# A change to a kernel

A Trainium2 kernel in raw Bass. Each change is traced through the code before it is run; then its result is given, and at the end why.

## The inputs

From the reference program:

~~~python
D_MODEL = 1024
BATCH = 1
SEQ = 2048
DEPTH = 1
GRID_W = 64
CTX_LEN = 256
ROPE_THETA = 10000.0
Q_BLOCK = 128
EPS = 1e-6
MLA_HEADS = 6
MLA_NOPE = 64
MLA_ROPE = 32
MLA_V = 64
MLA_Q_RANK = 256
MLA_KV_RANK = 128
GQA_HEADS = 6
GQA_KV_HEADS = 2
GQA_HEAD_DIM = 64
CONV_WIDTH = 256
D_FF = 4 * D_MODEL
MLA_OUT = MLA_HEADS * MLA_V
GQA_OUT = GQA_HEADS * GQA_HEAD_DIM
MIX_WIDTH = MLA_OUT + GQA_OUT + CONV_WIDTH
GQA_KV_W = GQA_KV_HEADS * GQA_HEAD_DIM
KV_COLS = MLA_KV_RANK + MLA_ROPE + 2 * GQA_KV_W
Q_COLS = MLA_Q_RANK + GQA_HEADS * GQA_HEAD_DIM
IN_COLS = KV_COLS + Q_COLS + 3 * CONV_WIDTH
ALPHA = (2.0 * DEPTH) ** 0.25
BETA = (8.0 * DEPTH) ** -0.25
N_MOD = 6
kernel_name = "hybrid_mla_gqa_shortconv_dit_trunk"
_drawn_inputs = setup_inputs
def setup_inputs(seed: int = 0) -> dict:
    key = jax.random.key(seed)
    ks = jax.random.split(key, 24)
    nrm = jax.random.normal
    f32 = jnp.float32
    d = D_MODEL
    return {
        "x": nrm(ks[0], (BATCH, SEQ, d), f32),
        "c": nrm(ks[1], (BATCH, d), f32),
        "ctx": nrm(ks[2], (BATCH, CTX_LEN, d), f32),
        "c_ctx": nrm(ks[3], (d,), f32),
        "w_ada": nrm(ks[4], (DEPTH, d, N_MOD * d), f32) * (0.5 * d ** -0.5),
        "b_ada": nrm(ks[5], (DEPTH, N_MOD * d), f32) * 0.01,
        "w_in": nrm(ks[6], (DEPTH, d, IN_COLS), f32) * d ** -0.5,
        "g_cq": 1.0 + 0.1 * nrm(ks[7], (DEPTH, MLA_Q_RANK), f32),
        "w_uq": nrm(ks[8], (DEPTH, MLA_Q_RANK, MLA_HEADS * (MLA_NOPE + MLA_ROPE)), f32) * MLA_Q_RANK ** -0.5,
        "g_ckv": 1.0 + 0.1 * nrm(ks[9], (DEPTH, MLA_KV_RANK), f32),
        "w_ukv": nrm(ks[10], (DEPTH, MLA_KV_RANK, MLA_HEADS * (MLA_NOPE + MLA_V)), f32) * MLA_KV_RANK ** -0.5,
        "g_qn": 1.0 + 0.1 * nrm(ks[11], (DEPTH, GQA_HEAD_DIM), f32),
        "g_kn": 1.0 + 0.1 * nrm(ks[12], (DEPTH, GQA_HEAD_DIM), f32),
        "w_conv": nrm(ks[13], (DEPTH, 3, CONV_WIDTH), f32) * 3.0 ** -0.5,
        "w_o": nrm(ks[14], (DEPTH, MIX_WIDTH, d), f32) * (BETA * MIX_WIDTH ** -0.5),
        "ln1_g": 1.0 + 0.1 * nrm(ks[15], (DEPTH, d), f32),
        "ln1_b": 0.02 * nrm(ks[16], (DEPTH, d), f32),
        "w_mlp1": nrm(ks[17], (DEPTH, d, D_FF), f32) * d ** -0.5,
        "w_mlp2": nrm(ks[18], (DEPTH, D_FF, d), f32) * (BETA * D_FF ** -0.5),
        "ln2_g": 1.0 + 0.1 * nrm(ks[19], (DEPTH, d), f32),
        "ln2_b": 0.02 * nrm(ks[20], (DEPTH, d), f32),
    }
def setup_inputs(seed=0):
    import zlib
    import numpy as np
    out = dict(_drawn_inputs(seed))
    spreads = {}
    factors = {'ctx': 8.0,
     'c_ctx': 8.0,
     'b_ada': 6.302,
     'g_cq': 8.0,
     'w_uq': 7.373,
     'g_ckv': 8.0,
     'g_qn': 8.0,
     'g_kn': 8.0,
     'ln1_b': 2.875,
     'ln2_b': 2.957}
    for name, (base, spread) in spreads.items():
        noise = np.random.default_rng([zlib.crc32(name.encode()), seed]).standard_normal(out[name].shape)
        drawn = base * np.exp(spread * noise) if base else spread * noise
        out[name] = __import__('jax').numpy.asarray(drawn.astype(out[name].dtype))
    for name, factor in factors.items():
        out[name] = (out[name] * factor).astype(out[name].dtype)
    return out
~~~

## The kernel

This version passes the check below. Parts that the changes do not touch are left out, as marked.

~~~python
from contextlib import ExitStack
import numpy as np
import concourse.bass as bass
from concourse import mybir
F32 = mybir.dt.float32
F32R = mybir.dt.float32r
ACT = mybir.ActivationFunctionType
ALU = mybir.AluOpType
AX = mybir.AxisListType
P = 128
D = 1024
T = 2048
# ... lines 13 to 22 left out
NOPE, ROPE = 64, 32
# ... lines 24 to 26 left out
FF = 4 * D
EPS = 1e-6
ALPHA = 2.0 ** 0.25
O_KPE, O_GV, O_CKV, O_GK, O_GQ, O_CQ, O_CH, O_CB, O_CC = 0, 32, 160, 288, 416, 800, 1056, 1312, 1568
# ... lines 31 to 43 left out
def stage_modulate(nc, g, a):
    with ExitStack() as ctx:
        sb = lambda n, s, d=F32: ctx.enter_context(nc.sbuf_tensor(n, s, d))
        sem = lambda n: early_semaphore(nc, g, n)
# ... lines 48 to 105 left out
        def _(dve):
            dve.wait_ge(e_done, 1)
            nc.vector.tensor_scalar(en[:, :], en[:, :], 1.0, None, ALU.add).then_inc(silu_step, 1)
# ... lines 109 to 121 left out
            nc.vector.tensor_tensor(g.mods[:, 0:16, :], ps[:, 0:32].rearrange("p (m c) -> p m c", c=2),
                                    g.b_ada[:, 0:16, None].to_broadcast([P, 16, 2]), ALU.add).then_inc(turn_step, 1)
            dve.wait_ge(turn_step, 3)
            nc.vector.tensor_scalar(g.mods[:, 8:16, :], g.mods[:, 8:16, :], 1.0, None, ALU.add).then_inc(turn_step, 1)
# ... lines 126 to 139 left out
def stage_project(nc, g, a):
    with ExitStack() as ctx:
# ... lines 142 to 144 left out
        sem = lambda n: early_semaphore(nc, g, "p_" + n)
# ... lines 146 to 313 left out
        def _(dve):
            nc.vector.memset(ss[:, :], 1.0).then_inc(normed, 1)
            dve.wait_ge(normed, 1)
            def split(n, c, pair):
                s, who = c % 2, 1 if c < CT else 0
                dve.wait_ge(x_in[s], pair * 16 + 16)
                for k in range(KD):
                    last = nc.vector.tensor_scalar(xt[s][:, k], xt[s][:, k], g.mods[:, 8 + k, who:who + 1],
                                                   g.mods[:, k, who:who + 1], ALU.mult, ALU.add)
                last.then_inc(modulated, 1)
            def work(n, c, is_x):
# ... lines 325 to 339 left out
                nc.vector.tensor_scalar(var[:, :], tmp[:, :], EPS, None, ALU.add).then_inc(var_set, 1)
# ... lines 341 to 344 left out
                link(nc.vector.tensor_scalar(tmp[:, :], tmp[:, :], -0.5, 1.5, ALU.mult, ALU.add))
# ... lines 346 to 381 left out
        def _(pool):
# ... lines 383 to 385 left out
            def work(n, c, is_x):
# ... lines 387 to 391 left out
                key = hs[:, O_KPE:O_KPE + ROPE].rearrange("p (f two) -> p f two", two=2)
                if not is_x:
                    nc.gpsimd.tensor_copy(kper[:, 0:16], key[:, :, 0])
                    nc.gpsimd.tensor_copy(kper[:, 16:32], key[:, :, 1]).then_inc(pool_done, 1)
# ... lines 396 to 398 left out
                nc.gpsimd.tensor_tensor(kpt[:, 0], key[:, :, 0], kcos, ALU.mult)
                nc.gpsimd.tensor_tensor(kpt[:, 1], key[:, :, 1], ksin, ALU.mult)
                nc.gpsimd.tensor_tensor(kpt[:, 2], key[:, :, 0], ksin, ALU.mult)
                nc.gpsimd.tensor_tensor(kpt[:, 3], key[:, :, 1], kcos, ALU.mult).then_inc(pool_step, 1)
                pool.wait_ge(pool_step, (n - CT) * 2 + 1)
                nc.gpsimd.tensor_tensor(kper[:, 0:16], kpt[:, 0], kpt[:, 1], ALU.subtract)
                nc.gpsimd.tensor_tensor(kper[:, 16:32], kpt[:, 2], kpt[:, 3], ALU.add)
# ... lines 406 to 414 left out
                nc.gpsimd.tensor_tensor(turned_pairs[:, :, :, 1], part(2), part(3), ALU.add).then_inc(pool_done, 1)
# ... lines 416 to 419 left out
        def _(pe):
            def split(n, c, pair):
                pass
            def work(n, c, is_x, half=None):
# ... lines 424 to 426 left out
                for b, (c0, cn) in enumerate(BANKS if is_x else BANKS[:1]):
                    if half is not None and b // 2 != half:
# ... lines 429 to 433 left out
                    for k in range(KD):
                        for lhs, rhs in ((u_hi, w_hi), (u_hi, w_lo), (u_lo, w_hi)):
                            mm = nc.tensor.matmul(main[:, b, 0:cn], lhs[s][:, k], rhs[:, k, c0:c0 + cn],
                                                  start=(k == 0 and rhs is w_hi and lhs is u_hi),
                                                  stop=(k == KD - 1 and lhs is u_lo))
# ... lines 439 to 471 left out
    sem = lambda n: g.expansion.enter_context(nc.semaphore("e_" + n))
# ... lines 473 to 475 left out
    for half, t in enumerate((g.ckv_hi, g.ckv_lo)):
        eng.dma_start(t[:, cols].bitcast(F32), g.ckv[half][:, cols]).then_inc(g.ckv_in[part], 16)
def load_cq(eng, g, b):
    for half, t in enumerate((g.cq_hi, g.cq_lo)):
        eng.dma_start(t[b][:, :, :].bitcast(F32), g.cq[half][:, :, b * QB:(b + 1) * QB].rearrange("c p t -> p c t")).then_inc(g.cq_in[b], 16)
def stage_expand(nc, g, a):
    with ExitStack() as ctx:
        sb = lambda n, s, d=F32: ctx.enter_context(nc.sbuf_tensor("e_" + n, s, d))
        ps = lambda n, s: ctx.enter_context(nc.psum_tensor("e_" + n, s, F32))
        sem = lambda n: ctx.enter_context(nc.semaphore("e_" + n))
# ... lines 486 to 511 left out
        PLACES = [(1, "v")] * VG + [(2, "v")] * VG + [(3, "ring")] * ITEMS + [(3, "end")] * ALONE
        assert len(PLACES) == len(MAX_ITEMS)
        maxima_at = lambda b, where, n: [PLACES.index((b, where)) + n] if (b, where) in PLACES else []
# ... lines 515 to 575 left out
        def _(dve):
# ... lines 577 to 587 left out
            for b in range(NQB):
# ... lines 589 to 602 left out
                nc.vector.tensor_tensor(ro[:, 1], rt[:, 2], rt[:, 3], ALU.add).then_inc(rope_set, 1)
# ... lines 604 to 671 left out
    for half, part in enumerate((slice(0, DH), slice(DH, P))):
# ... lines 673 to 683 left out
def open_slots(nc, g):
# ... lines 685 to 687 left out
    first, second = (g.low[:, 2048 * n:2048 * (n + 1)].rearrange("p (j n) -> p j n", j=4) for n in range(2))
    f = [front[:, n] for n in range(14)]
    g.slot_hi = f[0:4] + [first, f[9], f[10], f[8]]
    g.slot_lo = f[4:8] + [f[11], f[12], f[13], second]
    g.u = sb("stream", [P, 4, 512], F32)
    flat = lambda t: t.rearrange("p c n -> p (c n)")
    g.wo_hi, g.wo_lo = ([flat(t[k // 2][:, 2 * (k % 2):2 * (k % 2) + 2, :]) for k in range(KD)] for t in (g.slot_hi, g.slot_lo))
# ... lines 695 to 697 left out
    sem = lambda n: g.ctx.enter_context(nc.semaphore("o_" + n))
# ... lines 699 to 706 left out
        for half in range(2):
# ... lines 708 to 711 left out
def stage_attend(nc, g, a):
    with ExitStack() as ctx:
# ... lines 714 to 717 left out
        sem = lambda n: ctx.enter_context(nc.semaphore("a_" + n))
# ... lines 719 to 788 left out
        def _(sp):
# ... lines 790 to 829 left out
            for b in range(NSB):
# ... lines 831 to 840 left out
                if b - 1 in MOD_BLOCKS[:-1]:
                    n = MOD_BLOCKS.index(b - 1)
                    sp.wait_ge(ada_done, 2 * n + 1)
                    load_wa(n + 1)
                if b and part_in(b - 1) is not None:
# ... lines 846 to 864 left out
        steps_of = lambda b, steps, kt: sum(1 for s in steps if s <= kt)
# ... lines 866 to 870 left out
        def _(pool):
# ... lines 872 to 876 left out
            def conv(n, k):
# ... lines 878 to 893 left out
                elif k in (2, 4):
                    link(nc.gpsimd.tensor_tensor(cy[:, :], cy[:, :], ct[:, :], ALU.add))
# ... lines 896 to 904 left out
            for b in range(NSB):
                acc, n, part = acc_p[b % 2], 0, part_in(b)
                for j, kt in enumerate(POOL_STEPS):
# ... lines 908 to 917 left out
                    nc.gpsimd.tensor_tensor(acc[:, :], left[:, :], pf[(b * KT + kt) % NPF][:, :], ALU.add).then_inc(added_p, 1)
                    if part is not None and j in CONV:
# ... lines 920 to 923 left out
                nc.gpsimd.tensor_tensor(acc[:, :], acc[:, :], acc_d[b % 2][:, :], ALU.add).then_inc(added_p, 1)
# ... lines 925 to 965 left out
        def _(dve):
# ... lines 967 to 979 left out
            def den_add(b, kt):
                j = DVE_STEPS.index(kt)
# ... lines 982 to 992 left out
                nc.vector.tensor_tensor(acc[:, :], left[:, :], pf[(b * KT + kt) % NPF][:, :], ALU.add).then_inc(added_d, 1)
# ... lines 994 to 1009 left out
            for b in range(NSB):
                for kt in range(KT):
# ... lines 1012 to 1033 left out
                    if b in MOD_BLOCKS:
                        i = MOD_BLOCKS.index(b)
# ... lines 1036 to 1038 left out
                    if b in MOD_BLOCKS and kt == ADA_ADD:
                        dve.wait_ge(ada_done, 2 * i + 2)
                        m = slice(M0 + i * MT, M0 + (i + 1) * MT)
                        nc.vector.tensor_tensor(g.mods[:, m, :], t_ps[:, 0:2 * MT].rearrange("p (m c) -> p m c", c=2),
                                                g.b_ada[:, m, None].to_broadcast([P, MT, 2]), ALU.add).then_inc(ada_set, 1)
# ... lines 1044 to 1046 left out
            nc.vector.tensor_scalar(g.mods[:, 32:40, :], g.mods[:, 32:40, :], 1.0, None, ALU.add).then_inc(ada_set, 1)
        @block.tensor
        def _(pe):
# ... lines 1050 to 1107 left out
            def denominators(b):
                pe.wait_ge(added_p, NPA * (b + 1))
                need(pe, nrm_set, b)
                pe.wait_ge(ada_set, 2 * sum(1 for m in MOD_BLOCKS if m <= b))
# ... lines 1112 to 1127 left out
            for b in range(NSB):
                i = MOD_BLOCKS.index(b) if b in MOD_BLOCKS else None
                for kt in range(KT):
                    for half in range(2):
                        scores(b, kt, half, items_of(b, kt))
                    if i is not None and kt == ADA_TURN:
# ... lines 1134 to 1139 left out
                    if kt % BATCH == BATCH - 1:
# ... lines 1141 to 1144 left out
                        if i is not None and kt == ADA_BATCH:
# ... lines 1146 to 1159 left out
ORDER = (3, 5, 2, 4, 1, 7, 6)
LEFT = {1: ("11", "22", 1), 2: ("21", "22", 1), 3: ("11", None, 0), 4: ("22", None, 0), 5: ("11", "12", 1), 6: ("21", "11", -1), 7: ("12", "22", -1)}
RIGHT = {1: ("11", "22", 1), 2: ("11", None, 0), 3: ("12", "22", -1), 4: ("21", "11", -1), 5: ("22", None, 0), 6: ("11", "12", 1), 7: ("21", "22", 1)}
# ... lines 1163 to 1165 left out
SUMS = {side: [pos for pos, i in enumerate(ORDER) if table[i][1]] for side, table in (("left", LEFT), ("right", RIGHT))}
def slot_of(j):
    return (4 + j) % SLOTS
def plus(sign):
    return ALU.add if sign > 0 else ALU.subtract
def right_parts(u, i):
    quarter = {"11": u[0][:, 0:4], "21": u[0][:, 4:8], "12": u[1][:, 0:4], "22": u[1][:, 4:8]}
    first, second, sign = RIGHT[i]
    return quarter[first], quarter.get(second), sign
# ... lines 1175 to 1180 left out
def stage_mix(nc, g, a):
    with ExitStack() as ctx:
        sb = lambda n, s, d=F32: ctx.enter_context(nc.sbuf_tensor("o_" + n, s, d))
        ps = lambda n, s: ctx.enter_context(nc.psum_tensor("o_" + n, s, F32))
        sem = lambda n: ctx.enter_context(nc.semaphore("o_" + n))
        raw = lambda t: t.bitcast(F32)
        flat = lambda t: t.rearrange("p c n -> p (c n)")
        x, r, x1 = ([sb(f"{n}{i}", [P, D])[:, :] for i in range(2)] for n in ("x", "r", "x1"))
# ... lines 1189 to 1214 left out
        def target(p, pos):
            use, j = ring_use(p, pos), p % 4
            if use is None:
                return by_tile(g.slot_hi[slot_of(pos)][:, j, :]), by_tile(g.slot_lo[slot_of(pos)][:, j, :])
            return by_tile(ring_hi[use % RING]), by_tile(ring_lo[use % RING])
        def target_free(eng, p, pos):
            use = ring_use(p, pos)
            if use is not None:
                need(eng, uc_stored[use % RING], 32 * (use // RING))
        sums_before = lambda p, pos: len(SUMS["right"]) * p + SUMS["right"].index(pos)
        summed_lows = lambda k: NP * (k // len(SUMS["right"])) + SUMS["right"][k % len(SUMS["right"])] + 1
        @block.sync
        def _(sp):
# ... lines 1228 to 1232 left out
            def store_sums(p, poses):
                for pos in poses:
                    use = ring_use(p, pos)
                    if use is None:
# ... lines 1237 to 1244 left out
            def store_row(s):
                sp.wait_ge(x1_set, s + 1)
                sp.dma_start(g.x1[TILE[s] * P:(TILE[s] + 1) * P, :], x1[s % 2]).then_inc(x1_stored[s % 2], 16)
# ... lines 1248 to 1264 left out
        def _(act):
# ... lines 1266 to 1280 left out
            def highs(p):
                for pos, i in enumerate(ORDER):
                    first, second, sign = right_parts(u, i)
                    hi, lo = target(p, pos)
                    target_free(act, p, pos)
                    if second is None:
# ... lines 1287 to 1302 left out
        def _(dve):
# ... lines 1304 to 1307 left out
            nc.vector.tensor_tensor(u_cols[:, KD:2 * KD], u_cols[:, KD:2 * KD], g.mods[:, 24:32, 0], ALU.add).then_inc(cols_set, 1)
            def work(s):
# ... lines 1310 to 1319 left out
                nc.vector.scalar_tensor_tensor(out=at, in0=x[s % 2], scalar=ALPHA, in1=y[s % 2][:, :, :].rearrange("p b n -> p (b n)"), op0=ALU.mult, op1=ALU.add).then_inc(y_read, 1)
# ... lines 1321 to 1326 left out
                nc.vector.tensor_scalar(var[:, :], mv[:, 1:2], EPS, -0.5, ALU.add, ALU.mult).then_inc(var_set, 1)
# ... lines 1328 to 1330 left out
                link(nc.vector.scalar_tensor_tensor(out=rstd[:, :], in0=tmp[:, :], scalar=1.5, in1=rstd[:, :], op0=ALU.add, op1=ALU.mult))
# ... lines 1332 to 1336 left out
                nc.vector.tensor_tensor(x1[s % 2], at, ln_g, ALU.mult).then_inc(scaled, 1)
                dve.wait_ge(scaled, s + 1)
                nc.vector.tensor_tensor(x1[s % 2], x1[s % 2], ln_b, ALU.add).then_inc(x1_set, 1)
                assert seen[0] == STEPS, seen
            def lows(p):
                for pos, i in enumerate(ORDER):
                    first, second, sign = right_parts(u, i)
# ... lines 1344 to 1346 left out
                    if second is not None:
# ... lines 1348 to 1354 left out
        def _(pool):
            def sums(p):
                for pos in SUMS["right"]:
                    first, second, sign = right_parts(u, ORDER[pos])
# ... lines 1359 to 1362 left out
                    nc.gpsimd.tensor_tensor(total[k % SUM_RING], first, second, plus(sign)).then_inc(sum_set, 1)
# ... lines 1364 to 1385 left out
def stage_mlp(nc, g, a):
    g.banks.close()
    with ExitStack() as ctx:
        ps = lambda n, s: ctx.enter_context(nc.psum_tensor("f_" + n, s, F32))
        sem = lambda n: ctx.enter_context(nc.semaphore("f_" + n))
        raw = lambda t: t.bitcast(F32)
        flat = lambda t: t.rearrange("p c n -> p (c n)")
        sb = lambda n, s, d=F32: ctx.enter_context(nc.sbuf_tensor("f_" + n, s, d))
        slot_hi, slot_lo = g.slot_hi, g.slot_lo
        work, small = sb("work", [P, 12, 512]), g.cond_pad[:, :, :].rearrange("p k c -> p (k c)")[:, 0:144]
        with nc.sbuf_tensor("f_wx", [P, 2 * NP, 512], F32R) as wx:
            wx_hi, wx_lo = wx[:, 0:NP, :], wx[:, NP:2 * NP, :]
        NQ = FF // 2 // P
        PAIRS = 2 * NQ
        NS = len(SUMS["left"])
        bank = ps("bank", [P, 8, 512])
        unit = lambda k: work[:, k, :] if k < 12 else g.u[:, k - 12, :]
        total = [unit(e) for e in range(3)]
        h = [{c: unit(3 + 4 * i + k) for k, c in enumerate(("12", "21", "11", "22"))} for i in range(2)]
        hx = {pos: unit(11 + k) for k, pos in enumerate(SUMS["left"])}
        tail_u = stream_tiles(g)
        tail_total = unit(11)
        spare = (NP + 4) % SLOTS
        tail_hi, tail_lo = ([unit(7 + 2 * pos + part).bitcast(F32R) if pos < 2 else t[spare][:, (pos - 2) % 4, :] for pos in range(NP)]
                            for part, t in enumerate((slot_hi, slot_lo)))
        TAIL_SET = (0, 0, 1, 2, 2, 2, 2)
        OF_TURNED = {"11": "11", "12": "21", "21": "12", "22": "22"}
        ORDER2 = (2, 4, 3, 1, 6, 5, 7)
        PRODS = [(hf, i) for hf in range(2) for i in ORDER2]
# ... lines 1415 to 1421 stand in the diff
        y1 = [sb(f"y1{e}", [P, 2, 512])[:, :, :] for e in range(YN)]
        gate, ln_g, ln_b = (sb(n, [P, D])[:, :] for n in ("gate", "ln_g", "ln_b"))
        x1 = [sb(f"x1{e}", [P, 512])[:, :] for e in range(X1N)]
        yacc = [flat(work[:, 2 * t:2 * t + 2, :]) if t < 6 else flat(g.u[:, 2 * t - 12:2 * t - 10, :]) for t in range(8)]
        stats = small[:, 0:96].rearrange("p (t b s) -> p t b s", t=8, b=2)
        mv = small[:, 96:112].rearrange("p (t c) -> p t c", t=8)
        var, rstd, tiny = (small[:, 112 + 8 * k:120 + 8 * k] for k in range(3))
        w1_in = [sem(f"w1_in{i}") for i in range(2)]
        slot_in = [sem(f"slot_in{i}") for i in range(SLOTS)]
        sum_set, hi_set, lo_set, m_done = sem("sum_set"), sem("hi_set"), sem("lo_set"), sem("m_done")
        a_set, c_set, relu_set, h_set, x_set = (sem(n) for n in ("a_set", "c_set", "relu_set", "h_set", "x_set"))
        h_stored = [sem(f"h_stored{i}") for i in range(2)]
        tail_sum_set, tail_hi_set, tail_lo_set = sem("tail_sum_set"), sem("tail_hi_set"), sem("tail_lo_set")
        tail_stored = [sem(f"tail_stored{e}") for e in range(3)]
        x_in, y1_in, y2_in = ([sem(f"{n}{e}") for e in range(c)] for n, c in (("x_in", XN), ("y1_in", YN), ("y2_in", Y2N)))
# ... lines 1437 to 1442 stand in the diff
        block = ctx.enter_context(nc.Block())
        def w1_part(n, key):
            k, f = {"11": (0, 0), "12": (4, 0), "21": (0, P), "22": (4, P)}[key]
            return g.raw[:, n % 2, k:k + 4, f:f + P]
        sums_before = lambda n, pos: NS * n + SUMS["left"].index(pos)
        def stored(eng, n):
            if n >= 0:
                eng.wait_ge(h_stored[n % 2], 16 * NP * (n // 2 + 1))
        def total_free(eng, k):
            if k >= len(total):
                n, left = divmod(k - len(total), NS)
                eng.wait_ge(lo_set, NP * n + SUMS["left"][left] + 1)
        def slot_ready(eng, hf, pos):
            j = NP * hf + pos
            if j >= DIRECT:
                eng.wait_ge(slot_in[slot_of(j)], 32 * (2 if j >= SLOTS + DIRECT else 1))
        def tail_done(eng, which):
            for e in which:
                eng.wait_ge(tail_stored[e], 32 * TAIL_SET.count(e))
        def uc_load(eng, j):
            hf, pos = divmod(j, NP)
            for part, t in enumerate((slot_hi, slot_lo)):
                eng.dma_start(raw(t[slot_of(j)]), g.uc[hf, pos, part]).then_inc(slot_in[slot_of(j)], 16)
        DVE_ADDS = {2: (), 4: (("21", 1),), 3: (("22", 1),), 1: (("11", 1), ("22", 1)), 6: (("22", 1),), 5: (("12", 1), ("11", -1)), 7: (("11", 1),)}
        ACT_FIRST = {2: (("21", 1), ("22", -1)), 4: (("11", 1),), 3: (("12", 1),), 1: (), 6: (), 5: (), 7: ()}
        adds_before = lambda pr: 4 * sum(len(DVE_ADDS[i]) for _, i in PRODS[:pr])
        firsts_before = lambda pr: 4 * sum(len(ACT_FIRST[i]) for _, i in PRODS[:pr])
        quad = lambda key, tt: yacc[tt + (4 if key[0] == "2" else 0)][:, (512 if key[1] == "2" else 0):(1024 if key[1] == "2" else 512)]
        PRES = {4: ("21",), 6: ("22",), 5: ("12",), 7: ("11",)}
        PRE_ORDER = ("21", "22", "12", "11")
        FINISH = {6: range(4, 8), 7: range(0, 4)}
        LAST = len(PRODS) - 1
# ... lines 1475 to 1480 stand in the diff
            ready = EARLY
            for tau in range(NCH):
                for _ in range(2):
                    if ready <= tau + AHEAD and ready < NCH:
                        prep(ready)
                        ready += 1
                pr, k = tau // CH - 1, tau % CH
                if pr < 0:
                    continue
                hf, i = PRODS[pr]
                if k < 2:
                    for tt in (2 * k, 2 * k + 1):
                        evacuate(pr, tt)
                elif k < 4:
                    for key in PRES.get(i, ()):
                        for tt in (2 * k - 4, 2 * k - 3):
                            before_ln(hf, key, tt, pr)
                elif k < 6:
                    if i in FINISH:
                        finish(hf, FINISH[i], k - 4)
                    if pr == LAST - 1:
                        for tt in (2 * k - 8, 2 * k - 7):
                            before_last(tt)
            last()
        @block.sync
        def _(sp):
            for q in range(2):
# ... lines 1508 to 1514 left out
                        sp.dma_start(g.uc[1, pos, part][:, 3, :], raw(t[pos])).then_inc(tail_stored[TAIL_SET[pos]], 16)
            def load_w1(n):
                sp.wait_ge(sum_set, sums_before(n - 2, SUMS["left"][-1]) + 1)
                sp.wait_ge(lo_set, NP * (n - 2) + ORDER.index(4) + 1)
                sp.dma_start(g.raw[:, n % 2], a["w1"][n % NQ]).then_inc(w1_in[n % 2], 16)
            def stores(n):
                hf, q = divmod(n, NQ)
                for pos, i in enumerate(ORDER):
                    first, second, sign = LEFT[i]
                    if second is None:
                        sp.wait_ge(h_set, 4 * n + (3 if first == "11" else 4))
                    else:
                        sp.wait_ge(x_set, NS * n + SUMS["left"].index(pos) + 1)
                    sp.dma_start(g.hx[hf, i - 1][:, q, :], h[n % 2][OF_TURNED[first]] if second is None else hx[pos]).then_inc(h_stored[n % 2], 16)
            def chunk(cc):
                pr, c = divmod(cc, CH)
                hf, i = PRODS[pr]
                tile = slice(2 * c, 2 * c + 2)
                part = lambda key: a["w2"][int(key[0]) - 1, int(key[1]) - 1][:, tile, :]
                first, second, sign = RIGHT[i]
                if c == 0:
                    stored(sp, NQ * (hf + 1) - 2)
                    stored(sp, NQ * (hf + 1) - 1)
                if cc >= XN:
                    sp.wait_ge(clo, 2 * (cc - XN) + 1)
                else:
                    sp.wait_ge(sum_set, NS * PAIRS)
                    sp.wait_ge(lo_set, NP * (PAIRS - 1) + ORDER.index(4) + 1)
# ... lines 1543 to 1563 stand in the diff
            for n in range(PAIRS):
                if n + 2 < PAIRS:
                    load_w1(n + 2)
                if n == 0:
                    tail_stores()
                else:
                    stores(n - 1)
                if n == 1:
                    tail_done(sp, range(3))
                    uc_load(sp, NP)
            for cc in range(EARLY + 1):
                chunk(cc)
            stores(PAIRS - 1)
            loaded = 0
            ready = EARLY + 1
            for tau in range(NCH):
                if tau == 2:
                    sp.wait_ge(m_done, NP * PAIRS)
                    for row, name in ((ln_g, "ln2_g"), (ln_b, "ln2_b")):
                        sp.dma_start(row, a[name]).then_inc(rows_in, 16)
                    for k in range(X1N):
                        load_x1(k)
                    loaded = X1N
                for _ in range(2):
                    if ready <= tau + AHEAD + 1 and ready < NCH:
                        chunk(ready)
                        ready += 1
                pr, k = tau // CH - 1, tau % CH
# ... lines 1592 to 1597 stand in the diff
                            load_x1(loaded)
                            loaded += 1
                if k in (5, 6) and i in FINISH and not hf:
                    for t in FINISH[i][2 * (k - 5):2 * (k - 5) + 2]:
                        store_out(hf, t)
            for t in FINISH[6]:
                store_out(1, t)
            while loaded < len(PREFETCH):
                load_x1(loaded)
                loaded += 1
            for t in FINISH[7]:
                store_out(1, t)
            for done in out_stored:
                sp.wait_ge(done, 16 * 4)
            sp.wait_ge(last_stored, 16 * 8)
        @block.scalar
        def _(act):
            def high(n, pos):
                first, second, sign = LEFT[ORDER[pos]]
                if second is None:
                    act.wait_ge(w1_in[n % 2], 16 * (n // 2 + 1))
                else:
                    act.wait_ge(sum_set, sums_before(n, pos) + 1)
                if n:
                    act.wait_ge(m_done, NP * (n - 1) + pos + 1)
                out = wx_hi[:, pos, :]
                if second is None:
                    out, src = out.rearrange("p (k f) -> p k f", k=4), w1_part(n, first)
                else:
                    src = total[sums_before(n, pos) % 3]
                nc.scalar.activation(out, src, ACT.Copy).then_inc(hi_set, 1)
            def chunk_high(cc):
                pr, s, old = cc // CH, chunk_slot(cc), cc - SLOTS
                if cc == 0:
                    act.wait_ge(m_done, NP * NQ)
                elif old < 0:
                    act.wait_ge(m_done, NP * (PAIRS - 1) + cc)
                elif old % CH < CH - 1:
                    act.wait_ge(chunk_done, (CH - 1) * (old // CH) + old % CH + 1)
                else:
# ... lines 1638 to 1646 stand in the diff
            def prepare(n, pos):
                if n < PAIRS:
                    high(n, pos)
                elif pos in (4, 6):
                    chunk_high(pos // 2 - 2)
            def begin(n, key, pos, sign):
                act.wait_ge(m_done, NP * n + pos + 1)
                if n >= 2:
                    act.wait_ge(x_set, NS * (n - 1))
                    stored(act, n - 2)
                elif n == 1:
                    tail_done(act, (0,))
                nc.scalar.activation(h[n % 2][key], bank[:, (NP * n + pos) % 8, :], ACT.Copy, scale=sign).then_inc(a_set, 1)
            def square(n, key, k, ready):
                t = h[n % 2][key]
                act.wait_ge(c_set, 8 * n + ready)
                nc.scalar.activation(t, t, ACT.Relu).then_inc(relu_set, 1)
                act.wait_ge(relu_set, 4 * n + k)
                nc.scalar.activation(t, t, ACT.Square).then_inc(h_set, 1)
            def renew(n, pos):
                if n == NQ - 1 and 1 <= pos + 1 < NP:
                    j = NP + 1 + pos
                    act.wait_ge(m_done, NP * n + pos + 1)
                    if pos == 0:
                        tail_done(act, range(3))
                    uc_load(act, j)
            def tail(n, pos):
                if n:
                    return
                first, second, sign = right_parts(tail_u, ORDER[pos])
                if pos == 6:
                    tail_done(act, (1,))
                if second is not None:
                    act.wait_ge(tail_sum_set, SUMS["right"].index(pos) + 1)
# ... lines 1681 to 1718 left out
            def first(pr, tt):
                hf, i = PRODS[pr]
                for key, sign in ACT_FIRST[i]:
                    act.wait_ge(tt_done, 4 * pr + tt + 1)
                    if hf:
                        act.wait_ge(out_stored[int(key[0]) - 1], 16 * 4)
# ... lines 1725 to 1727 left out
                    nc.scalar.activation(quad(key, tt), bank[:, 4 * (pr % 2) + tt, :], ACT.Copy, scale=float(sign)).then_inc(first_set, 1)
# ... lines 1729 to 1732 left out
            def before_ln(hf, key, tt, pr):
                if key in ("22", "11") and tt == 3:
                    root(hf, FINISH[PRODS[pr][1]][0], 4)
# ... lines 1736 to 1740 left out
        def _(dve):
            def low(n, pos):
                first, second, sign = LEFT[ORDER[pos]]
                dve.wait_ge(hi_set, NP * n + pos + 1)
                hi, lo = wx_hi[:, pos, :], wx_lo[:, pos, :]
                if second is None:
# ... lines 1747 to 1751 left out
            def chunk_low(cc):
# ... lines 1753 to 1756 left out
                nc.vector.tensor_tensor(slot_lo[s][:, 2:4, :], y1[cc % YN], slot_hi[s][:, 2:4, :], ALU.subtract).then_inc(clo, 1)
# ... lines 1758 to 1762 left out
            def add(n, key, pos, sign, k, begun):
# ... lines 1764 to 1766 left out
                t = h[n % 2][key]
                nc.vector.tensor_tensor(t, t, bank[:, (NP * n + pos) % 8, :], plus(sign)).then_inc(c_set, 1)
            def sums_of_h(n):
# ... lines 1770 to 1774 left out
                for pos in SUMS["left"]:
                    first, second, sign = LEFT[ORDER[pos]]
                    t = h[n % 2]
                    nc.vector.tensor_tensor(hx[pos], t[OF_TURNED[first]], t[OF_TURNED[second]], plus(sign)).then_inc(x_set, 1)
            def tail(n, pos):
                if n:
                    return
                first, second, sign = right_parts(tail_u, ORDER[pos])
                dve.wait_ge(tail_hi_set, pos + 1)
                if second is not None:
# ... lines 1785 to 1788 left out
            for n in range(PAIRS):
                add(n, "12", 1, 1, 1, 3)
# ... lines 1791 to 1796 left out
                add(n, "22", 2, -1, 2, 4)
                prepare(n + 1, 2)
                tail(n, 2)
                add(n, "21", 3, 1, 3, 4)
                add(n, "11", 3, 1, 4, 4)
                prepare(n + 1, 3)
                tail(n, 3)
                add(n, "11", 4, 1, 5, 4)
                add(n, "22", 4, 1, 6, 4)
                prepare(n + 1, 4)
                tail(n, 4)
                add(n, "11", 5, 1, 7, 4)
                prepare(n + 1, 5)
                tail(n, 5)
                add(n, "22", 6, 1, 8, 4)
# ... lines 1812 to 1819 left out
            def evacuate(pr, tt):
                hf, i = PRODS[pr]
                for n, (key, sign) in enumerate(DVE_ADDS[i]):
# ... lines 1823 to 1825 left out
                    out = quad(key, tt)
                    nc.vector.tensor_tensor(out, out, bank[:, 4 * (pr % 2) + tt, :], plus(sign)).then_inc(add_set, 1)
            def before_ln(hf, key, tt, pr):
                k = pre_index(hf, key, tt)
                half, t = int(key[1]) - 1, tt + (4 if key[0] == "2" else 0)
                y = quad(key, tt)
                dve.wait_ge(add_set, adds_before(pr) + len(DVE_ADDS[PRODS[pr][1]]) * (tt + 1))
                residual(hf, key, tt)
                nc.vector.bn_stats(stats[:, t, half, :], y).then_inc(stat_set, 1)
                if key in ("22", "11") and tt == 3 and pr < LAST:
                    norms(hf, FINISH[PRODS[pr][1]][0], 4, k)
            def norms(hf, t0, n, k):
# ... lines 1838 to 1842 left out
                link(ins)
                if n == 1:
                    nc.vector.tensor_scalar(var[:, c], mv[:, c, 1], EPS, -0.5, ALU.add, ALU.mult).then_inc(var_set, 1)
                else:
                    nc.vector.tensor_scalar(var[:, c], mv[:, c, 1], EPS, None, ALU.add).then_inc(var_set, 1)
                dve.wait_ge(std_set, stat_index(hf, t0) + 1)
                link(nc.vector.reciprocal(rstd[:, c], rstd[:, c]))
                if n == 1:
                    link(nc.vector.scalar_tensor_tensor(out=tiny[:, c], in0=rstd[:, c], scalar=rstd[:, c], in1=var[:, c], op0=ALU.mult, op1=ALU.mult))
                    link(nc.vector.scalar_tensor_tensor(out=rstd[:, c], in0=tiny[:, c], scalar=1.5, in1=rstd[:, c], op0=ALU.add, op1=ALU.mult))
                    return
                link(nc.vector.tensor_tensor(tiny[:, c], rstd[:, c], rstd[:, c], ALU.mult))
                link(nc.vector.tensor_tensor(tiny[:, c], tiny[:, c], var[:, c], ALU.mult))
                link(nc.vector.tensor_scalar(tiny[:, c], tiny[:, c], -0.5, 1.5, ALU.mult, ALU.add))
                link(nc.vector.tensor_tensor(rstd[:, c], rstd[:, c], tiny[:, c], ALU.mult))
            def scale(hf, t):
                k = finish_index(hf, t)
                dve.wait_ge(rows_in, 32)
                nc.vector.scalar_tensor_tensor(out=yacc[t], in0=yacc[t], scalar=mv[:, t, 0:1], in1=ln_g, op0=ALU.subtract, op1=ALU.mult).then_inc(centred, 1)
                dve.wait_ge(centred, k + 1)
                nc.vector.scalar_tensor_tensor(out=yacc[t], in0=yacc[t], scalar=rstd[:, t:t + 1], in1=ln_b, op0=ALU.mult, op1=ALU.add).then_inc(scaled, 1)
            def finish(hf, tiles, k):
                for t in tiles[2 * k:2 * k + 2]:
                    scale(hf, t)
            def residual(hf, key, tt):
                k = pre_index(hf, key, tt)
                half = int(key[1]) - 1
                y = quad(key, tt)
# ... lines 1871 to 1878 stand in the diff
                residual(1, "11", tt)
            def last():
                for tt in range(4):
                    k, part = pre_index(1, "11", tt), y1[tt % YN][:, 0, :]
                    y = quad("11", tt)
                    dve.wait_ge(tt_done, 4 * LAST + tt + 1)
                    nc.vector.tensor_tensor(part, bank[:, 4 * (LAST % 2) + tt, :], gate[:, 0:512], ALU.mult).then_inc(last_mid, 1)
                    dve.wait_ge(last_mid, tt + 1)
                    nc.vector.tensor_tensor(y, y, part, ALU.add).then_inc(add_set, 1)
                    dve.wait_ge(add_set, adds_before(LAST) + tt + 1)
                    nc.vector.bn_stats(stats[:, tt, 0, :], y).then_inc(stat_set, 1)
                    norms(1, tt, 1, k)
                    scale(1, tt)
            steps(chunk_low, evacuate, before_ln, finish, last, before_last)
        @block.gpsimd
        def _(pool):
            def sums(n, pos):
                first, second, sign = LEFT[ORDER[pos]]
                pool.wait_ge(w1_in[n % 2], 16 * (n // 2 + 1))
                j = sums_before(n, pos)
                total_free(pool, j)
                out = total[j % 3].rearrange("p (k f) -> p k f", k=4)
# ... lines 1901 to 1907 stand in the diff
                pool.wait_ge(y2_in[k % Y2N], 16 * (k // Y2N + 1))
                nc.gpsimd.tensor_tensor(y1[cc % YN], y1[cc % YN], y2[k % Y2N], plus(sign)).then_inc(y_sum, 1)
            def prepare(n, pos):
                if n == PAIRS:
                    if pos in (4, 6):
                        chunk_sum(pos // 2 - 2)
                elif pos in SUMS["left"]:
                    sums(n, pos)
            def tail(n, pos):
                if n or pos not in SUMS["right"]:
                    return
                first, second, sign = right_parts(tail_u, ORDER[pos])
                k = SUMS["right"].index(pos)
                if k:
                    pool.wait_ge(tail_lo_set, SUMS["right"][k - 1] + 1)
                nc.gpsimd.tensor_tensor(by_tile(tail_total), first, second, plus(sign)).then_inc(tail_sum_set, 1)
            for pos in SUMS["left"]:
                sums(0, pos)
            for n in range(PAIRS):
                for pos in range(NP):
                    prepare(n + 1, pos)
                    tail(n, pos)
            steps(chunk_sum, lambda *_: None, lambda *_: None, lambda *_: None, lambda: None)
        @block.tensor
        def _(pe):
            for n in range(PAIRS):
                hf, q = divmod(n, NQ)
                for pos in range(NP):
# ... lines 1936 to 1958 left out
            for pr in range(LAST):
# ... lines 1960 to 1964 left out
                for c in range(CH):
                    cc = pr * CH + c
                    pe.wait_ge(clo, 2 * cc + 2)
                    for f in range(2):
                        for tt in range(4):
                            if c == 0 and f == 0 and pr >= 2:
                                old = pr - 2
                                n_add, n_first = len(DVE_ADDS[PRODS[old][1]]), len(ACT_FIRST[PRODS[old][1]])
# ... lines 1973 to 1976 left out
                            mm = two(pr, tt, chunk_slot(cc), f, c == 0 and f == 0, c == CH - 1 and f == 1)
                            if c == CH - 1 and f == 1:
                                mm.then_inc(tt_done, 1)
                    if c < CH - 1:
                        mm.then_inc(chunk_done, 1)
            for c in range(TOGETHER):
                cc = LAST * CH + c
                pe.wait_ge(clo, 2 * cc + 2)
                for f in range(2):
                    for tt in range(4):
                        if c == 0 and f == 0:
                            pe.wait_ge(add_set, adds_before(LAST - 2) + len(DVE_ADDS[PRODS[LAST - 2][1]]) * (tt + 1))
                        two(LAST, tt, chunk_slot(cc), f, c == 0 and f == 0, False)
            for tt in range(4):
                for c in range(TOGETHER, CH):
                    cc = LAST * CH + c
                    pe.wait_ge(clo, 2 * cc + 2)
                    for f in range(2):
                        mm = two(LAST, tt, chunk_slot(cc), f, False, c == CH - 1 and f == 1)
                mm.then_inc(tt_done, 1)
def make_shared(nc, ctx, a):
    g = Shared()
    g.early = []
    sb = lambda n, s, d=F32: ctx.enter_context(nc.sbuf_tensor(n, s, d))
    g.ident, g.minus_ident_r = sb("ident", [P, P]), sb("minus_ident_r", [P, P], F32R)
    g.ones = sb("ones_f", [P, P])
    g.cond = sb("cond_silu", [P, KD * 2])
    g.cond_pad, g.sel = sb("cond_pad", [P, KD, 32]), sb("row_sel", [P, 2])
    g.b_ada = sb("b_ada_c", [P, 48])
    g.mods = sb("mods", [P, 48, 2])
    g.gcol = sb("gcol", [P, 9])
    g.low = sb("low", [P, 4096], F32R)
    two = lambda t: t.rearrange("p (k c) -> p k c", k=2)
    g.uq_hi, g.uq_lo, g.ukv_hi, g.ukv_lo = two(g.low[:, 0:1280]), two(g.low[:, 1280:2560]), g.low[:, 2560:3328], g.low[:, 3328:4096]
    dram = lambda n, s: nc.dram_tensor(n, s, F32, kind="Internal").ap()
    g.ckv = dram("s_ckv", [2, P, KEYS])
    g.cq = dram("s_cq", [2, 2, P, T])
    g.kg = dram("s_kg", [2, HKV * DH, KEYS])
    g.kpe = dram("s_kpe", [2, ROPE, KEYS])
    g.vg = dram("s_vg", [HKV, P, KT, DH])
    g.qg = dram("s_qg", [2, HG * DH, T])
    g.conv_p, g.conv_b = dram("s_conv_p", [2, P, T]), dram("s_conv_b", [2, P, T])
    g.qn, g.qr = dram("s_qn", [2, HM * NOPE, T]), dram("s_qr", [2, 2, HM * 16, T])
    g.kn = dram("s_kn", [2, HM * NOPE, KEYS])
    g.vm = dram("s_vm", [HM, P, KT, DH])
    g.mix = dram("s_mix", [2, TT, P, KD, P])
# ... lines 2023 to 2028 stand in the diff
    with ExitStack() as ctx:
        g = make_shared(nc, ctx, a)
        g.ctx, g.banks = ctx, ctx.enter_context(ExitStack())
        g.w_in = ctx.enter_context(ExitStack())
        g.w_hi, g.w_lo = (g.w_in.enter_context(nc.sbuf_tensor(f"win_{part}", [P, KD, NCOL], F32R)) for part in ("hi", "lo"))
        g.xt = [g.w_in.enter_context(nc.sbuf_tensor(f"xt{i}", [P, KD, P], F32)) for i in range(2)]
        for stage in stages or STAGES:
            stage(nc, g, a)
def rope_tables():
    t = np.arange(T)
    row, col = (t // 64).astype(np.float32), (t % 64).astype(np.float32)
    out = []
    for dim in (DH, ROPE):
        n = dim // 4
        inv = (np.float32(10000.0) ** (-np.arange(n, dtype=np.float32) / np.float32(n))).astype(np.float32)
        ang = np.concatenate([row[:, None] * inv, col[:, None] * inv], axis=-1)
        out += [np.cos(ang).astype(np.float32), np.sin(ang).astype(np.float32)]
    return out
def lay_out(x, c, ctx, c_ctx, w_ada, b_ada, w_in, g_cq, w_uq, g_ckv, w_ukv, g_qn, g_kn,
            w_conv, w_o, ln1_g, ln1_b, w_mlp1, w_mlp2, ln2_g, ln2_b):
    f = lambda t: np.ascontiguousarray(t)
    tiles = lambda t: f(t.reshape(-1, P, KD, P).transpose(0, 3, 2, 1))
    rep = lambda row: f(np.broadcast_to(row, (P, row.size)))
    cg, sg, cr, sr = rope_tables()
    w = w_in[0]
    kv, q = 416, 640
    cols = [w[:, 128:160], w[:, 288:416], w[:, 0:128], w[:, 160:288], w[:, kv + 256:kv + q], w[:, kv:kv + 256], w[:, kv + q:]]
    uq, ukv, pad = w_uq[0].reshape(QR, HM, QK), w_ukv[0].reshape(KVR, HM, 2 * DH), np.zeros((QR, 32), np.float32)
    out = {
# ... lines 2058 to 2069 left out
        "w1": f(w_mlp1[0].reshape(KD, P, 2, FF // 2 // P, P).transpose(3, 1, 0, 2, 4).reshape(FF // 2 // P, P, KD, 2 * P)),
        "w2": f(w_mlp2[0].reshape(2, FF // 2 // P, P, 2, 512).transpose(0, 3, 2, 1, 4)),
# ... lines 2072 to 2086 left out
~~~

## The check

Each version is built for the chip and then run in the instruction-level simulator with its race detector on. The run must end, and the outputs must be finite and agree with the reference within bounds. A version can fail by a data race, a semaphore race, a deadlock, NaN or inf, wrong values, a read of memory that it has not written, or a refusal by the build. The simulator fills memory that was never written with NaN and refuses most reads of bytes that still belong to an earlier tile. The race detector takes semaphore waits and drains, with what follows from them, as order. Queue order serves between TensorE's matmuls and transposes, except in the row-tile case below; on another engine it does not order a compute instruction's write after an earlier compute instruction's read, whatever the distance. It also counts as data races, when nothing orders them, two engines on one PSUM bank and 32-partition quadrant, reads included; two matmuls from different row tiles of one tiling mode into one bank and quadrant; and two Pool instructions in which different Q7 cores both read or both write the same 16 partitions, the cores being counted from each operand's start partition. A wait on an engine's compute instruction covers its earlier compute instructions. Most reads of SBUF or PSUM bytes last written under another tensor's name are refused, padding included.

## Change 1, to the kernel above

~~~diff
--- before.py
+++ after.py
@@ -1415,7 +1415,8 @@
         CH = NQ // 2
         NCH = len(PRODS) * CH
         chunk_slot = lambda cc: (2 + cc) % SLOTS
-        chunk_sums = [cc for cc in range(NCH) if RIGHT[PRODS[cc // CH][1]][1]]
+        kept = lambda cc: PRODS[cc // CH][1] == 7
+        chunk_sums = [cc for cc in range(NCH) if RIGHT[PRODS[cc // CH][1]][1] and not (kept(cc) and PRODS[cc // CH][0])]
         XN, YN, Y2N, X1N = 2, 3, 2, 2
         x_raw = [g.raw_rows[:, e, :].rearrange("p (c n) -> p c n", c=2) for e in range(XN)]
         y2 = [g.raw_rows[:, XN + e, :].rearrange("p (c n) -> p c n", c=2) for e in range(Y2N)]
@@ -1437,6 +1438,7 @@
         y_sum, chi, clo, chunk_done, tt_done = (sem(n) for n in ("y_sum", "chi", "clo", "chunk_done", "tt_done"))
         first_set, add_set, gate_step, rows_in = sem("first_set"), sem("add_set"), sem("gate_step"), sem("rows_in")
         x1_in = [sem(f"x1_in{e}") for e in range(X1N)]
+        y_kept, last_rows_in = sem("y_kept"), [sem(f"last_rows_in{e}") for e in range(Y2N)]
         mid, pre_set, stat_set, step, var_set, std_set, last_mid, centred, scaled, last_stored = (sem(n) for n in (
             "mid", "pre_set", "stat_set", "step", "var_set", "std_set", "last_mid", "centred", "scaled", "last_stored"))
         out_stored = [sem(f"out_stored{half}") for half in (1, 2)]
@@ -1475,6 +1477,8 @@
         pre_index = lambda hf, key, tt: 16 * hf + 4 * PRE_ORDER.index(key) + tt
         finish_index = lambda hf, t: 8 * hf + (t - 4 if t >= 4 else t + 4)
         stat_index = lambda hf, t: 2 * hf + (0 if t >= 4 else 1 + (t if hf else 0))
+        in_rows = lambda hf, key, tt: hf == 1 and key[0] == "1" and tt < Y2N
+        PREFETCH = [(hf, key, tt) for hf in range(2) for key in PRE_ORDER for tt in range(4) if not in_rows(hf, key, tt)]
         AHEAD, EARLY = 5, 2
         TOGETHER = 3
         def steps(prep, evacuate, before_ln, finish, last, before_last=lambda tt: None):
@@ -1543,21 +1547,30 @@
                 sp.dma_start(x_raw[cc % XN], g.hx[hf, i - 1][:, tile, :]).then_inc(x_in[cc % XN], 16)
                 if cc >= YN:
                     sp.wait_ge(clo, 2 * (cc - YN) + 2)
+                    if kept(cc - YN) and not PRODS[(cc - YN) // CH][0]:
+                        sp.wait_ge(y_kept, 16 * ((cc - YN) % CH + 1))
                 else:
                     sp.wait_ge(m_done, NP * (PAIRS - 1) + 2 * cc + 2)
+                if kept(cc) and hf:
+                    sp.wait_ge(y_kept, 16 * CH)
+                    sp.dma_start(y1[cc % YN], g.y7[:, tile, :]).then_inc(y1_in[cc % YN], 16)
+                    return
                 sp.dma_start(y1[cc % YN], part(first)).then_inc(y1_in[cc % YN], 16)
                 if second is not None:
                     k = chunk_sums.index(cc)
                     if k >= Y2N:
                         sp.wait_ge(y_sum, k - Y2N + 1)
                     sp.dma_start(y2[k % Y2N], part(second)).then_inc(y2_in[k % Y2N], 16)
-            PREFETCH = [(hf, key, tt) for hf in range(2) for key in PRE_ORDER for tt in range(4)]
             def load_x1(k):
                 hf, key, tt = PREFETCH[k]
                 if k >= X1N:
-                    sp.wait_ge(pre_set, k - X1N + 1)
+                    sp.wait_ge(pre_set, pre_index(*PREFETCH[k - X1N]) + 1)
                 t, half = tt + (4 if key[0] == "2" else 0), int(key[1]) - 1
                 sp.dma_start(x1[k % X1N], g.x1[hf * 1024 + t * P:hf * 1024 + (t + 1) * P, half * 512:(half + 1) * 512]).then_inc(x1_in[k % X1N], 16)
+            def load_last_rows():
+                sp.wait_ge(y_sum, len(chunk_sums))
+                for t in range(Y2N):
+                    sp.dma_start(flat(y2[t]), g.x1[1024 + t * P:1024 + (t + 1) * P, :]).then_inc(last_rows_in[t], 16)
             def store_out(hf, t):
                 sp.wait_ge(scaled, finish_index(hf, t) + 1)
                 sp.dma_start(a["out"][0, hf * 1024 + t * P:hf * 1024 + (t + 1) * P, :], yacc[t]).then_inc(last_stored if hf else out_stored[t // 4], 16)
@@ -1592,6 +1605,8 @@
                 if pr < 0:
                     continue
                 hf, i = PRODS[pr]
+                if pr == LAST - 2 and k == 0:
+                    load_last_rows()
                 if k in (3, 4) and i in PRES:
                     for _ in range(2):
                         if loaded < len(PREFETCH):
@@ -1638,9 +1653,11 @@
                     act.wait_ge(tt_done, 4 * (old // CH + 1))
                 act.wait_ge(x_in[cc % XN], 16 * (cc // XN + 1))
                 nc.scalar.activation(slot_hi[s][:, 0:2, :], x_raw[cc % XN], ACT.Copy).then_inc(chi, 1)
-                if RIGHT[PRODS[pr][1]][1]:
+                if cc in chunk_sums:
                     n = chunk_sums.index(cc)
                     act.wait_ge(y_sum, n + 1)
+                    if kept(cc):
+                        act.dma_start(g.y7[:, 2 * (cc % CH):2 * (cc % CH) + 2, :], y1[cc % YN]).then_inc(y_kept, 16)
                 else:
                     act.wait_ge(y1_in[cc % YN], 16 * (cc // YN + 1))
                 nc.scalar.activation(slot_hi[s][:, 2:4, :], y1[cc % YN], ACT.Copy).then_inc(chi, 1)
@@ -1871,8 +1888,14 @@
                 dve.wait_ge(gate_step, 2)
                 nc.vector.tensor_tensor(y, y, gate[:, half * 512:(half + 1) * 512], ALU.mult).then_inc(mid, 1)
                 dve.wait_ge(mid, k + 1)
-                dve.wait_ge(x1_in[k % X1N], 16 * (k // X1N + 1))
-                nc.vector.scalar_tensor_tensor(out=y, in0=x1[k % X1N], scalar=ALPHA, in1=y, op0=ALU.mult, op1=ALU.add).then_inc(pre_set, 1)
+                if in_rows(hf, key, tt):
+                    dve.wait_ge(last_rows_in[tt], 16)
+                    x_tile = flat(y2[tt])[:, half * 512:(half + 1) * 512]
+                else:
+                    n = PREFETCH.index((hf, key, tt))
+                    dve.wait_ge(x1_in[n % X1N], 16 * (n // X1N + 1))
+                    x_tile = x1[n % X1N]
+                nc.vector.scalar_tensor_tensor(out=y, in0=x_tile, scalar=ALPHA, in1=y, op0=ALU.mult, op1=ALU.add).then_inc(pre_set, 1)
                 dve.wait_ge(pre_set, k + 1)
             def before_last(tt):
                 dve.wait_ge(add_set, adds_before(LAST))
@@ -1901,7 +1924,7 @@
                 nc.gpsimd.tensor_tensor(out, w1_part(n, first), w1_part(n, second), plus(sign)).then_inc(sum_set, 1)
             def chunk_sum(cc):
                 first, second, sign = RIGHT[PRODS[cc // CH][1]]
-                if second is None:
+                if cc not in chunk_sums:
                     return
                 k = chunk_sums.index(cc)
                 pool.wait_ge(y1_in[cc % YN], 16 * (cc // YN + 1))
@@ -2023,6 +2046,7 @@
     g.x1 = dram("s_x1", [T, D])
     g.uc = dram("s_uc", [2, NP, 2, P, 4, 512])
     g.hx = dram("s_hx", [2, NP, P, FF // 2 // P, 512])
+    g.y7 = dram("s_y7", [P, FF // 2 // P, 512])
     return g
 STAGES = [stage_modulate, stage_project, stage_expand, stage_attend, stage_mix, stage_mlp]
 def build(nc, a, stages=None):
~~~

### Trace

1. Hunks in diff order.
 - `kept`, `chunk_sums`: with NQ = 16, CH = 8 and 14 products, NCH = 112. Product 7 is pr 6 (cc 48..55) and pr 13 (cc 104..111); the latter leaves `chunk_sums`.
 - New semaphores `y_kept` (one) and `last_rows_in` (two).
 - `in_rows` and a shorter `PREFETCH`, moved up.
 - SP `chunk`: an extra wait on `y_kept` before y1 reuse, and a reload of `g.y7` in half 1. `load_x1` has a new wait index. `load_last_rows` fills the y2 buffers from `g.x1`.
 - SP loop: `load_last_rows` is called at pr 11, k 0 (tau 96).
 - ACT `chunk_high`: tests `cc in chunk_sums`, and issues a DMA of y1 to `g.y7` with `.then_inc(y_kept, 16)`.
 - DVE `residual`: reads x from y2 or x1.
 - Pool `chunk_sum`: skips chunks outside `chunk_sums`.
 - New DRAM tensor `g.y7`, [P, 16, 512].

2. Is the value kept in half 0 the one needed in half 1? `part` reads `a["w2"][...][:, tile, :]`, with no hf in it. RIGHT[7] is `("21", "22", 1)`, so the sum for tile c is the same in both halves. cc 48 stores tiles 0:2 and cc 104 reloads tiles 0:2. Values and shapes [P, 2, 512] agree.

3. Sum counts. RIGHT has a second term for products 1, 3, 4, 6 and 7: 40 chunks in half 0 and 32 in half 1, so 72. Pool, ACT and SP all index through `chunk_sums`, so `y_sum` n+1 still matches the n-th Pool add. The last summed chunk is cc 95 (product 6, pr 11). For cc 104..111 Pool returns, SP issues one `y1_in[cc % YN]` and returns, and ACT takes the else branch, `16 * (cc // YN + 1)`. Each cc still adds exactly 16 to its y1 slot, so the counts hold.

4. The y2 reuse. `load_last_rows` waits for `y_sum` 72, and Pool is the only printed reader of y2 before that reload, so both buffers are free. Could SP block there? At tau 96 SP has issued chunks up to 102, and Pool's sum 95 belongs to its tau 90. Its loads went out long before. DVE first reads these rows at pr 12, k 2 (tau 106), after `last_rows_in[tt]` reaches 16; each row has its own semaphore. The bytes are 1024 floats wide, matching a full row of `g.x1`. No cycle appears.

5. Prefetch. 28 entries remain. Entries 24, 25 are (1,"12",2..3) and 26, 27 are (1,"11",2..3). Loads 22..25 go out at pr 11, and 26, 27 at pr 12, k 3. Entry 26 waits on `pre_index(1,"12",2) + 1` = 16+8+2+1 = 27, met by DVE's residual at k 3, which uses entry 24, loaded earlier. Entry 27 waits for 28, likewise. `before_last` needs entries 26, 27 at k 5, after SP's k 3. Does the parity match? DVE uses `PREFETCH.index`, the same number SP used, so slots and counts match. The middle case, entry 18 at pr 8, waits for pre_index of entry 16, 17; in half 0 the formula equals the old one.

6. The y1 store. ACT runs `act.wait_ge(y_sum, n + 1)` and then the DMA from `y1[cc % YN]`. The Pool write is thus finished before the read. DVE and ACT only read y1 alongside it. The next writer of slot cc % 3 is SP's load for cc + 3, guarded by `clo` and by `sp.wait_ge(y_kept, 16 * ((cc - YN) % CH + 1))`. Can SP's wait be a deadlock? cc 51 is loaded at SP's tau 45, while ACT issues store 48 at its tau 43 and needs only loads up to 48. It ends.

7. Does that wait identify the store it is for? By hand:
 - cc 51: SP waits for `y_kept` 16, meant for store 48 out of y1[0].
 - ACT, after store 48, runs the copy to `slot_hi`, then cc 49: slot wait, `x_in`, `y_sum`, then store 49 out of y1[1], and afterwards store 50 out of y1[2]. No line on ACT waits on `y_kept`.
 - Loads 49 and 50 precede SP's wait for cc 51, so stores 49 and 50 do not depend on that wait passing.
 
 So stores 48, 49 and 50 can be in flight together, all adding 16 to one semaphore. Would issue order from ACT save it? The Trainium skill's DMA page says completion is not FIFO per issuing engine, and that two in-flight DMAs sharing one semaphore let a lower threshold pass on the later DMA's increments; it asks for one semaphore per in-flight slot. The threshold 16 can be met by store 49's increments, or by a mix.

8. Does another wait at cc 51 close it? `clo` 2*48+2 = 98 covers DVE's subtract on chunk 48, which follows `chi`. `chi` comes from the ACT activation, and a DMA queued before it on ACT is not completed by that. Nothing printed waits for store 48 alone. The same holds at cc 52 (threshold 32, with stores 49..51 possible) and in the middle, cc 54 (threshold 64). By the last, cc 58 (threshold 128), all eight stores must be complete, which is sound. The reload wait `16 * CH` is likewise a full total.

9. Contrast inside the kernel: `y1_in`, `x_in`, `x1_in` and `w1_in` are arrays by slot, and `tail_stored` is awaited only at totals of its set. `y_kept` is the one semaphore here awaited at intermediate values with several DMAs outstanding.

10. Remaining places. The `g.y7` read is ordered by the full total 128. `last()` writes y1 as scratch after half 1, where no store reads y1. The ACT-issued plain DMA from SBUF to DRAM is legal, and SBUF does not grow.

11. Forecast. The intermediate waits on `y_kept` at cc 51 to 57 can be met by increments of different, unordered stores. That holds from the program's structure, not from a rare timing. The consequence would be SP overwriting y1[0] while store 48 still reads it, a data race behind the same fault; the ambiguous semaphore is met first. Everything else closed, so a semaphore race is expected.

Verdict before the run: it fails with a semaphore race (chance of passing: 19 in 100).

### Result

The version failed with a semaphore race.

~~~text
SemaphoreRace: SP (I-17935) waits for semaphore $241 f_y_kept >= 16, which can be met by Activation (I-20363) (incremented it to 16) and also by Activation (I-20371) (incremented it to 32): on hardware the wait may pass after either.
~~~

## Trying a fix

Step 7 found this: SP's wait `f_y_kept >= 16` is the one for cc 51; the two Activation increments, to 16 and 32, are two of ACT's unordered stores. Each store must start only after its predecessor's completion; one ACT wait supplies that without another semaphore.

~~~diff
--- before.py
+++ after.py
@@ -1658,4 +1658,6 @@
                     act.wait_ge(y_sum, n + 1)
                     if kept(cc):
+                        if cc % CH:
+                            act.wait_ge(y_kept, 16 * (cc % CH))
                         act.dma_start(g.y7[:, 2 * (cc % CH):2 * (cc % CH) + 2, :], y1[cc % YN]).then_inc(y_kept, 16)
                 else:
~~~

Store 49 now starts after `y_kept` reaches 16, so its increment follows the one SP's threshold counts; the same holds for each store up to 55. SP's thresholds 16 to 128 then name single stores, and the reload still needs 128. ACT waits only for its own issued DMA, so no cycle forms, and no semaphore is added. The remaining risk is a fault in the prefetch or y2 reuse that this message hid. Chance of passing: 88 in 100.

The patched version passed the check.

The run confirms that one ACT wait before each store but the first closes the semaphore race, and no later fault showed; it was not run on a chip. The wait adds more order than needed: no two of the stores can be in flight together, though they may read different buffers. "Each store must start only after its predecessor's completion" is false: one semaphore per y1 buffer would do, with the `g.y7` reload waiting for the totals of all three, since the next store from a buffer follows SP's wait before it refills that buffer. No other printed place needs the mend.

## Why change 1 failed

The Trainium skill's DMA page gives the rule: completion is not FIFO per issuing engine, and DMAs in flight on one semaphore can together satisfy a lower threshold. Before the change only engines read y1, and SP's `clo` wait covered them before each refill.

On a chip SP could refill a y1 buffer while the old store still reads it, putting wrong rows in `g.y7`; that harm was not run.

The trace in hindsight. The forecast was right. Step 7 decided it, and step 8 correctly showed that the `clo` wait of 98 covers DVE's subtract and what it follows, but not the store.

Recounted: 40 + 32 = 72 sums, 28 prefetch entries, the wait of 27 for entry 26, and the full totals at cc 58 and at the reload all hold. Step 3's count for cc 104..111 holds too.

Step 9 is too wide: "`y_kept` is the one semaphore here awaited at intermediate values with several DMAs outstanding". The printed `h_stored` is also awaited below its final total, at `16 * NP * (n // 2 + 1)`, with several stores per step on it. There ACT's `begin` waits for a step's full total before the next stores on that semaphore can follow, which no printed line did for `y_kept`.

The failing run left the prefetch and y2 reuse of steps 4 and 5 open; the patched version kept both and passed.

To carry over. When a change adds DMAs that share one semaphore, check at each wait for less than the full total that every increment it does not count is ordered after the wait, or after the increments that it counts. If an increment is ordered after neither, the threshold does not show which DMA has finished. One semaphore per buffer in flight is one cure, if the buffer's next DMA follows the wait; a wait before each DMA for the one before it is another.
